# A change to a kernel

A Trainium2 kernel in Tile for eight cores. Each change is traced through the code before it is run; then its result is given, and at the end why.

## The inputs

From the reference program:

~~~python
D_MODEL = 2048
BATCH = 1
SEQ = 512
DEPTH = 1
MIX_WIDTH = D_MODEL
HG_DK = 128
HG_DV = 128
HG_HEADS = (MIX_WIDTH // 2) // HG_DV
HG_K = HG_HEADS * HG_DK
HG_V = HG_HEADS * HG_DV
GDN_DK = 128
GDN_DV = 128
GDN_HEADS = (MIX_WIDTH - HG_V) // GDN_DV
GDN_K = GDN_HEADS * GDN_DK
GDN_V = GDN_HEADS * GDN_DV
CONV_W = 4
CHUNK = 64
D_FF = 4 * D_MODEL
N_DIR = 2
EPS = 1e-6
IN_SPLITS = (HG_K, HG_K, HG_K, HG_V, HG_V,
             GDN_K, GDN_K, GDN_V, GDN_V,
             N_DIR * GDN_HEADS, N_DIR * GDN_HEADS)
IN_COLS = sum(IN_SPLITS)
kernel_name = "hymba_style_hgrn2_gated_deltanet_encoder_layer"
_first_inputs = setup_float32
_narrow_inputs = setup_float32
~~~

The reference program's inputs, by name, type and shape, before any split over the cores:

~~~text
x: bfloat16 [1, 512, 2048]
norm1_w: bfloat16 [1, 2048]
w_in: bfloat16 [1, 2048, 9248]
hg_lb_logits_fwd: bfloat16 [2, 1024]
hg_lb_logits_bwd: bfloat16 [2, 1024]
hg_norm_w: bfloat16 [1, 128]
gdn_conv_w: bfloat16 [1, 4, 3072]
gdn_a_log: bfloat16 [1, 2, 8]
gdn_dt_bias: bfloat16 [1, 2, 8]
gdn_norm_w: bfloat16 [1, 128]
w_out: bfloat16 [1, 2048, 2048]
norm2_w: bfloat16 [1, 2048]
w_mlp_in: bfloat16 [1, 2048, 8192]
w_mlp_out: bfloat16 [1, 8192, 2048]
final_norm_w: bfloat16 [2048]
~~~

## The kernel

This version passes the check below. Parts that the changes do not touch are left out, as marked.

~~~python
from contextlib import ExitStack
import numpy as np
import ml_dtypes
import concourse.bass as bass
import concourse.tile as tile
from concourse import mybir
ALL8 = ("core_a", "core_b", "hbm")
GROUPS = [list(range(8))]
BF = mybir.dt.bfloat16
F32 = mybir.dt.float32
U8 = mybir.dt.uint8
ACT = mybir.ActivationFunctionType
ALU = mybir.AluOpType
P, T, D, KT = 128, 512, 2048, 16
EPS = 1e-6
S_HQ, S_HFF, S_HFB, S_HI, S_HG, S_GQ, S_GK, S_GV, S_GZ = range(9)
def input_shard_spec():
    return {
        "hg_lb_logits_fwd": (None, ALL8),
        "hg_lb_logits_bwd": (None, ALL8),
        "gdn_a_log": (None, None, ALL8),
        "gdn_dt_bias": (None, None, ALL8),
        "norm2_w": (None, ALL8),
        "w_out": (None, None, ALL8),
        "w_mlp_in": (None, None, ALL8),
        "w_mlp_out": (None, None, ALL8),
        "final_norm_w": (ALL8,),
    }
def _const_bf():
    i = np.arange(P)
    ident = np.eye(P)
    s, t = i[:, None], i[None, :]
    neg_f = np.where(s <= t, 0.0, -1e9)
    neg_b = np.where(s >= t, 0.0, -1e9)
    tf, tb = s <= t, s >= t
    return np.concatenate([ident, neg_f, neg_b, tf, tb, ~tf, ~tb], 1).astype(ml_dtypes.bfloat16)
def _const_u8():
    r = np.arange(P)
    parts = []
    for l in range(7):
        sz = 1 << l
        cols = np.arange(P).reshape(-1, 2, sz)
        for kind in range(2):
            c = cols[:, 0 if kind == 0 else 1, :].reshape(-1)
            want = 1 if kind == 0 else 0
            m = ((r[:, None] // (2 * sz)) == (c[None, :] // (2 * sz))) & (((r[:, None] // sz) % 2) == want)
            parts.append(m)
    s, t = r[:, None], r[None, :]
    same = (s // 64) == (t // 64)
    parts.append(same & (s <= t))
    parts.append(same & (s >= t))
    return np.concatenate(parts, 1).astype(np.uint8)
def kernel(tc, ins, outs):
    nc = tc.nc
    out = outs[0]
    V, S, G, PE = nc.vector, nc.scalar, nc.gpsimd, nc.tensor
    cbf_np, cu_np = _const_bf(), _const_u8()
    cbf_d = nc.inline_tensor(cbf_np, name="cbf_tab")
    cu_d = nc.inline_tensor(cu_np, name="cu_tab")
    pid = nc.sync.partition_id()
    pid_v = nc.vector.partition_id()
    with ExitStack() as top:
        wp = top.enter_context(tc.sbuf_pool(name="wp", bufs=1))
        cp = top.enter_context(tc.sbuf_pool(name="cp", bufs=1))
        pp = top.enter_context(tc.psum_pool(name="pp", bufs=1))
        ph1 = ExitStack()
        winp = top.enter_context(tc.sbuf_pool(name="winp", bufs=1))
        cq = ph1.enter_context(tc.sbuf_pool(name="cq", bufs=1))
        xst = ExitStack()
        xp = xst.enter_context(tc.sbuf_pool(name="xp", bufs=1))
        NB = {"s": 3, "h": 2, "a": 1}
        def psg(name, shape=(P, 512), dt=F32, tag="s"):
            return pp.tile(list(shape), dt, name=name, tag=tag, bufs=NB[tag])
        def psm(name, shape=(P, 512), dt=F32):
            return pp.tile(list(shape), dt, name=name, tag="mm", bufs=2)
        S.preload_act_table_set("natural_log_exp_and_others")
        x = ins["x"]
        rows = cq.tile([64, P], BF, name="rows")
        S.dma_start(out=rows[0:16, :], in_=ins["norm1_w"][0, :].rearrange("(a b) -> a b", b=P))
        cbf = cp.tile([P, cbf_np.shape[1]], BF, name="cbf")
        nc.sync.dma_start(out=cbf[:, 0:128], in_=cbf_d[:, 0:128])
        xt = []
        def load_x(tt):
            t_ = xp.tile([P, D], BF, name=f"xt{tt}")
            nc.sync.dma_start(out=t_[:], in_=x[0, tt * P:(tt + 1) * P, :])
            xt.append(t_)
        for tt in range(4):
            load_x(tt)
        ident = cbf[:, 0:128]
        neg = [cbf[:, 128:256], cbf[:, 256:384]]
        w_in = ins["w_in"]
        wst = {}
        EV = KT * 256 + 32
        pair = {}
        def load_stream(si):
            n_ = len(wst)
            if n_ % 2 == 0:
                pair[0] = winp.tile([P, EV], BF, name=f"wpair{n_ // 2}", tag=f"pair{n_ // 2}")
            t_ = pair[0][:, (n_ % 2) * 2048:(n_ % 2) * 2048 + 2048].rearrange("p (k c) -> p k c", c=P)
            nc.sync.dma_start(out=t_, in_=w_in[0, :, bass.ds(pid * P + si * 1024, P)].rearrange("(k p) c -> p k c", p=P))
            wst[si] = t_
        wtok = winp.tile([P, KT, 160], BF, name="wtok", tag="wtok")
        nc.sync.dma_start(out=wtok[:, :, 0:128], in_=w_in[0, :, bass.ds(pid * P + S_HI * 1024, P)].rearrange("(k p) c -> p k c", p=P))
        nc.sync.dma_start(out=wtok[:, :, 128:160], in_=w_in[0, :, 9216:9248].rearrange("(k p) c -> p k c", p=P))
        load_stream(S_GK)
        scal = cq.tile([P, 4], BF, name="scal")
        nc.sync.dma_start(out=scal[:, 0:2], in_=ins["gdn_a_log"][0].rearrange("d h -> h d").partition_broadcast(P))
        nc.sync.dma_start(out=scal[:, 2:4], in_=ins["gdn_dt_bias"][0].rearrange("d h -> h d").partition_broadcast(P))
        nc.sync.dma_start(out=cbf[:, 128:], in_=cbf_d[:, 128:])
        rows2 = cq.tile([32, P], BF, name="rows2")
        for s_ in (1, 0, 2):
            nc.sync.dma_start(out=rows2[4 * s_:4 + 4 * s_, :], in_=ins["gdn_conv_w"][0, :, bass.ds(pid * P + s_ * 1024, P)])
        G.dma_start(out=rows2[12:14, :], in_=ins["norm2_w"][0, :].rearrange("(a b) -> a b", b=P))
        G.dma_start(out=rows2[14:15, :], in_=ins["hg_norm_w"][:, :])
        G.dma_start(out=rows2[15:16, :], in_=ins["gdn_norm_w"][:, :])
        G.dma_start(out=rows2[16:18, :], in_=ins["hg_lb_logits_fwd"][:, :])
        G.dma_start(out=rows2[18:20, :], in_=ins["hg_lb_logits_bwd"][:, :])
        load_stream(S_HFF)
        cu = cq.tile([P, cu_np.shape[1]], U8, name="cu")
        nc.sync.dma_start(out=cu[:], in_=cu_d[:, :])
        for si in (S_HFB, S_GQ, S_GV, S_HQ, S_GZ, S_HG):
            load_stream(si)
        wo = wp.tile([P, KT, 256], BF, name="wo")
        nc.sync.dma_start(out=wo[:], in_=ins["w_out"][0].rearrange("(k p) c -> p k c", p=P))
        xown = cp.tile([P, 4, 256], BF, name="xown")
        nc.sync.dma_start(out=xown[:], in_=x[0, :, bass.ds(pid * 256, 256)].rearrange("(a p) c -> p a c", p=P))
        w1 = wp.tile([P, KT, 1024], BF, name="w1", tag="w1")
        for h in range(4):
            nc.sync.dma_start(out=w1[:, 4 * h:4 * h + 4, :], in_=ins["w_mlp_in"][0, 512 * h:512 * h + 512, :].rearrange("(k p) c -> p k c", p=P))
        fnw = cp.tile([P, 256], BF, name="fnw")
        nc.sync.dma_start(out=fnw[:], in_=ins["final_norm_w"][0:256].partition_broadcast(P))
        tri = [cbf[:, 384:512], cbf[:, 512:640]]
        ntri = [cbf[:, 640:768], cbf[:, 768:896]]
        epsc = cp.tile([P, 2], F32, name="epsc")
        G.memset(epsc[:, 0:1], EPS)
        G.memset(epsc[:, 1:2], 128 * EPS)
        ones1 = cq.tile([P, P], BF, name="ones1")
        G.memset(ones1[:], 1.0)
        ones128 = cq.tile([P, P], BF, name="ones128")
        G.memset(ones128[:], 128.0)
        onesm = cp.tile([P, P], BF, name="onesm")
        G.memset(onesm[:], 1.0 / 128)
        zer = cq.tile([P, P], BF, name="zer")
        G.memset(zer[:], 0.0)
        rsF = cq.tile([P, T], BF, name="rsF")
        G.memset(rsF[:], 1.0)
        G.memset(rsF[:].rearrange("p (n c) -> p n c", c=64)[:, :, 0:1], 0.0)
        rsB = cq.tile([P, T], BF, name="rsB")
        G.memset(rsB[:], 1.0)
        G.memset(rsB[:].rearrange("p (n c) -> p n c", c=64)[:, :, 63:64], 0.0)
        rps = psg("rps", (P, 64), BF, "a")
        PE.transpose(rps[:, 0:16], rows[0:16, :], ident[0:16, 0:16])
        n1T = cq.tile([P, 16], F32, name="n1T")
        V.tensor_copy(n1T[:], rps[:, 0:16])
        def zero_bank(ap_):
            PE.matmul(ap_, zer[:], zer[:].unsqueeze(1).broadcast_to([P, 4, P]), start=True, stop=False, skip_group_check=True)
        ht = winp.tile([P, KT, T], BF, name="ht", tag="ht")
        ss1 = cp.tile([P, 4], F32, name="ss1")
        rstd1 = cp.tile([P, 4], F32, name="rstd1")
        junk = xp.tile([P, D], BF, name="junk")
        vhg = winp.tile([P, 4, P], BF, name="vhg")
        bg = winp.tile([P, 4, 4], F32, name="bg")
        pieces = ((0, 8, "s"), (8, 5, "h"))
        xps = {}
        def x_stats(tt):
            if tt == 0:
                S.activation(junk[:, 0:1024], xt[tt][:, 0:1024], ACT.Square, accum_out=ss1[:, tt:tt + 1])
                V.scalar_tensor_tensor(out=junk[:, 1024:2048], in0=xt[tt][:, 1024:2048], scalar=1.0, in1=xt[tt][:, 1024:2048],
                                       op0=ALU.mult, op1=ALU.mult, accum_out=rstd1[:, tt:tt + 1])
                V.tensor_tensor(out=ss1[:, tt:tt + 1], in0=ss1[:, tt:tt + 1], in1=rstd1[:, tt:tt + 1], op=ALU.add)
            else:
                S.activation(junk[:], xt[tt][:], ACT.Square, accum_out=ss1[:, tt:tt + 1])
            S.activation(rstd1[:, tt:tt + 1], ss1[:, tt:tt + 1], ACT.Ln, scale=1.0 / D, bias=epsc[:, 0:1])
            S.activation(rstd1[:, tt:tt + 1], rstd1[:, tt:tt + 1], ACT.Exp, scale=-0.5)
        def x_scale(tt):
            V.tensor_scalar(xt[tt][:], xt[tt][:], rstd1[:, tt:tt + 1], None, op0=ALU.mult)
        def x_tr(tt):
            for i_, (k0, nk, tag) in enumerate(pieces):
                ps = psg(f"xT{tt}{k0}", (P, nk, P), BF, tag)
                for j in range(nk):
                    PE.transpose(ps[:, j, :], xt[tt][:, (k0 + j) * P:(k0 + j + 1) * P], ident)
                xps[tt, i_] = ps
            if tt % 2 == 0:
                xps[tt // 2] = psm(f"xTs{tt // 2}", (P, 2, 3, P), BF)
            for j in range(3):
                PE.transpose(xps[tt // 2][:, tt % 2, j, :], xt[tt][:, (13 + j) * P:(14 + j) * P], ident)
        def x_ev(tt, i_):
            k0, nk, _ = pieces[i_]
            V.tensor_tensor(out=ht[:, k0:k0 + nk, tt * P:(tt + 1) * P], in0=xps[tt, i_][:],
                            in1=n1T[:, k0:k0 + nk].unsqueeze(2).broadcast_to([P, nk, P]), op=ALU.mult)
        def x_ev_act(hf):
            for j in range(3):
                S.activation(ht[:, 13 + j, hf * 256:hf * 256 + 256].rearrange("p (c t) -> p c t", c=2), xps[hf][:, :, j, :],
                             ACT.Copy, scale=n1T[:, 13 + j:14 + j])
        tkp = {}
        def tok_mm(tt):
            if tt % 2 == 0:
                tkp[tt // 2] = psg(f"tok{tt // 2}", (P, 2, 160), tag="ah"[tt // 2])
            for kt in range(KT):
                PE.matmul(tkp[tt // 2][:, tt % 2, :], ht[:, kt, tt * P:(tt + 1) * P], wtok[:, kt, :], start=kt == 0, stop=kt == KT - 1)
        def tok_ev(half):
            h2 = slice(half * 2, half * 2 + 2)
            V.tensor_copy(bg[:, h2, :].unsqueeze(3), tkp[half][:, :, 128:160].rearrange("p t (a h) -> p t a h", h=8)[:, :, :, bass.ds(pid_v, 1)])
            S.copy(vhg[:, h2, :], tkp[half][:, :, 0:128])
        with tc.manual_schedule(engines={mybir.EngineType.PE, mybir.EngineType.DVE, mybir.EngineType.Activation}):
            x_stats(0)
            x_scale(0)
            x_tr(0)
            x_stats(1)
            x_ev(0, 0)
            x_scale(1)
            x_ev(0, 1)
            x_tr(1)
            x_stats(2)
            x_ev(1, 0)
            x_scale(2)
            x_ev(1, 1)
            x_tr(2)
            x_stats(3)
            x_ev_act(0)
            x_scale(3)
            x_tr(3)
            x_ev(2, 0)
            x_ev(2, 1)
            x_ev_act(1)
            tok_mm(0)
            tok_mm(1)
            x_ev(3, 0)
            x_ev(3, 1)
            tok_ev(0)
        xst.close()
        sp = ph1.enter_context(tc.sbuf_pool(name="sp", bufs=1, reuse_waits="tile"))
        rp2 = psg("rp2", (P, 64), BF, "a")
        PE.transpose(rp2[:, 0:20], rows2[0:20, :], ident[0:20, 0:20])
        cols = cp.tile([P, 20], F32, name="cols")
        V.tensor_copy(cols[:], rp2[:, 0:20])
        n2T = cols[:, 12:14]
        hgn, gdnn = cols[:, 14:15], cols[:, 15:16]
        CL = -40.0
        def tmp(name, tag, bufs):
            return sp.tile([P, T], F32, name=name, tag=tag, bufs=bufs)
        def proj(si, name, tag, bufs):
            ps = psm(name)
            for kt in range(KT):
                PE.matmul(ps[:], wst[si][:, kt, :], ht[:, kt, :], start=kt == 0, stop=kt == KT - 1)
            u = tmp(name + "_u", tag, bufs)
            with tc.high_priority(2000):
                V.tensor_scalar(u[:], ps[:], CL, None, op0=ALU.max)
            return u
        dg = cq.tile([P, 12, P], BF, name="dg")
        for i in (4, 5, 6, 7, 0, 1, 2, 3, 8, 9, 10, 11):
            V.tensor_scalar(dg[:, i, :], ident, cols[:, i:i + 1], None, op0=ALU.mult)
        def conv_stream(si, name, cidx, outdt):
            ps = psm(name)
            for kt in range(KT):
                PE.matmul(ps[:], wst[si][:, kt, :], ht[:, kt, :], start=kt == 0, stop=kt == KT - 1)
            u = sp.tile([P, T + 3], BF, name=name + "_pad", tag="upad", bufs=2)
            G.memset(u[:, 0:2], 0.0)
            G.memset(u[:, T + 2:T + 3], 0.0)
            with tc.high_priority(2000):
                S.copy(u[:, 2:T + 2], ps[:])
            pc = psg(name + "_c", tag="a")
            for j in range(4):
                PE.matmul(pc[:], dg[:, cidx * 4 + j, :], u[:, j:j + T], start=j == 0, stop=j == 3)
            uc = tmp(name + "_uc", "tc", 4)
            e = tmp(name + "_e", "tc", 4)
            o = uc if outdt == F32 else sp.tile([P, T], outdt, name=name + "_s")
            with tc.high_priority(400):
                V.tensor_scalar(uc[:], pc[:], CL, None, op0=ALU.max)
                S.activation(e[:], uc[:], ACT.Exp, scale=-1.0)
                S.activation(e[:], e[:], ACT.Ln, bias=1.0)
                S.activation(e[:], e[:], ACT.Exp, scale=-1.0)
                V.tensor_tensor(out=o[:], in0=uc[:], in1=e[:], op=ALU.mult)
            return o, e
        def l2n(oe, name, ones, eps):
            o, rn = oe
            sq = sp.tile([P, T], BF, name=name + "_sq", tag="sq", bufs=2)
            S.activation(sq[:], o[:], ACT.Square)
            pn = psg(name + "_n", tag="a")
            PE.matmul(pn[:], ones[:], sq[:], start=True, stop=True)
            S.activation(rn[:], pn[:], ACT.Ln, bias=eps)
            S.activation(rn[:], rn[:], ACT.Exp, scale=-0.5)
            r = sp.tile([P, T], BF, name=name + "_nb")
            V.tensor_tensor(out=r[:], in0=o[:], in1=rn[:], op=ALU.mult)
            return r
        ks = conv_stream(S_GK, "gk", 1, F32)
        tok_mm(2)
        tok_mm(3)
        with tc.high_priority(2000):
            tok_ev(1)
        beta = sp.tile([P, 4, 2], F32, name="beta")
        V.tensor_scalar(beta[:], bg[:, :, 0:2], CL, None, op0=ALU.max)
        S.activation(beta[:], beta[:], ACT.Exp, scale=-1.0)
        S.activation(beta[:], beta[:], ACT.Ln, bias=1.0)
        S.activation(beta[:], beta[:], ACT.Exp, scale=-1.0)
        nbeta = sp.tile([P, 4, 2], F32, name="nbeta")
        V.tensor_scalar(nbeta[:], beta[:], -1.0, None, op0=ALU.mult)
        za = sp.tile([P, 4, 2], F32, name="za")
        V.tensor_tensor(out=za[:], in0=bg[:, :, 2:4], in1=scal[:, 2:4].unsqueeze(1).broadcast_to([P, 4, 2]), op=ALU.add)
        ab = sp.tile([P, 4, 2], F32, name="ab")
        V.scalar_tensor_tensor(out=ab[:], in0=za[:], scalar=-1.0, in1=za[:], op0=ALU.mult, op1=ALU.max)
        S.activation(ab[:], ab[:], ACT.Exp, scale=-1.0)
        S.activation(ab[:], ab[:], ACT.Ln, bias=1.0)
        sfp = sp.tile([P, 4, 2], F32, name="sfp")
        V.scalar_tensor_tensor(out=sfp[:], in0=za[:], scalar=0.0, in1=ab[:], op0=ALU.max, op1=ALU.add)
        ea = sp.tile([P, 2], F32, name="ea")
        S.activation(ea[:], scal[:, 0:2], ACT.Exp)
        g = sp.tile([P, 2, 4], F32, name="g")
        V.scalar_tensor_tensor(out=g[:].rearrange("p d c -> p c d"), in0=sfp[:], scalar=-1.0,
                               in1=ea[:].unsqueeze(1).broadcast_to([P, 4, 2]), op0=ALU.mult, op1=ALU.mult)
        g3 = sp.tile([P, 3, 8], BF, name="g3")
        gr = sp.tile([P, 2, 8], F32, name="gr")
        gv = g[:].rearrange("p d c -> p (d c)")
        V.tensor_copy(g3[:, 0, :], gv)
        V.tensor_tensor(out=gr[:, 0, :], in0=gv, in1=g3[:, 0, :], op=ALU.subtract)
        V.tensor_copy(g3[:, 1, :], gr[:, 0, :])
        V.tensor_tensor(out=gr[:, 1, :], in0=gr[:, 0, :], in1=g3[:, 1, :], op=ALU.subtract)
        V.tensor_copy(g3[:, 2, :], gr[:, 1, :])
        pcg = psg("pcg", (P, 2, 3, 4))
        for d in range(2):
            for i_, lh in enumerate((tri[d], ntri[d], ones1[:])):
                for k_ in range(3):
                    PE.matmul(pcg[:, d, i_, :], lh, g3[:, k_, d * 4:d * 4 + 4], start=k_ == 0, stop=k_ == 2)
        ngc = sp.tile([P, 2, 4], F32, name="ngc")
        V.tensor_scalar(ngc[:], pcg[:, :, 0, :], -1.0, None, op0=ALU.mult)
        ec = sp.tile([P, 2, 3, 4], F32, name="ec")
        S.activation(ec[:], pcg[:], ACT.Exp)
        egB, ET = [], []
        for d in range(2):
            pb = psg(f"gcB{d}", (P, 4, P))
            for c in range(4):
                for k_ in range(3):
                    PE.matmul(pb[:, c, :], g3[:, k_, d * 4 + c:d * 4 + c + 1].broadcast_to([P, P]), tri[d], start=c + k_ == 0, stop=False, skip_group_check=True)
            e_ = sp.tile([P, T], BF, name=f"egB{d}")
            S.activation(e_[:], pb[:].rearrange("p c t -> p (c t)"), ACT.Exp)
# ... lines 336 to 338 left out
            et = sp.tile([P, 4, P], BF, name=f"ET{d}")
# ... lines 340 to 343 left out
        xn2T = cp.tile([P, 2, 4, P], BF, name="xn2T")
        idf2 = cp.tile([P, P], F32, name="idf2")
# ... lines 346 to 350 left out
        for d in range(2):
            n_ = sp.tile([P, 4, P], BF, name=f"nat{d}")
# ... lines 353 to 358 left out
        kT = sp.tile([P, 4, P], BF, name="kT")
        S.copy(kT[:], pk[:])
        kd, kst = [], []
        for d in range(2):
            a_ = sp.tile([P, 4, P], BF, name=f"kd{d}")
            G.tensor_tensor(out=a_[:], in0=kT[:], in1=ec[:, d, 0, :].unsqueeze(2).broadcast_to([P, 4, P]), op=ALU.mult)
            b_ = sp.tile([P, 4, P], BF, name=f"kst{d}")
# ... lines 366 to 368 left out
        X, Z, Y = [], [], []
        for d in range(2):
            x_ = sp.tile([P, 4, P], BF, name=f"X{d}")
            z_ = sp.tile([P, 4, P], BF, name=f"Z{d}")
            y_ = sp.tile([P, 4, P], BF, name=f"Y{d}")
# ... lines 374 to 378 left out
            Y.append(y_)
        def colsel(t_, l, par):
            sz = 1 << l
            return t_[:].rearrange("p c (j b s) -> p (c j) b s", b=2, s=sz)[:, :, par, :]
        def lmask(l, kind):
            m = cu[:, (l * 2 + kind) * 64:(l * 2 + kind) * 64 + 64]
            return m
        def mview(ap_, l):
            return ap_.rearrange("p c (j s) -> p (c j) s", s=1 << l)
        cum = cq.tile([P, 14, 4, 64], U8, name="cum")
        G.tensor_copy(cum[:], cu[:, 0:896].rearrange("p (a b) -> p a b", b=64).unsqueeze(2).broadcast_to([P, 14, 4, 64]))
        def halfc(t_, l, par):
            return t_.rearrange("p (j b s) -> p j b s", b=2, s=1 << l)[:, :, par, :]
        for d in range(2):
# ... lines 393 to 422 left out
        dl = sp.tile([P, 2], F32, name="dl")
        V.tensor_tensor(out=dl[:], in0=cols[:, 16:20:2], in1=cols[:, 17:20:2], op=ALU.subtract)
        V.tensor_scalar(dl[:], dl[:], CL, None, op0=ALU.max)
        lbt = sp.tile([P, 2], F32, name="lbt")
        S.activation(lbt[:], dl[:], ACT.Exp, scale=-1.0)
        S.activation(lbt[:], lbt[:], ACT.Ln, bias=1.0)
        nlk = sp.tile([P, 2], F32, name="nlk")
        V.scalar_tensor_tensor(out=nlk[:], in0=dl[:], scalar=-1.0, in1=lbt[:], op0=ALU.mult, op1=ALU.subtract)
# ... lines 431 to 434 left out
        for d, si in ((0, S_HFF), (1, S_HFB)):
# ... lines 436 to 452 left out
        vs, _ = conv_stream(S_GV, "gv", 2, BF)
# ... lines 454 to 458 left out
        for d in range(2):
            qk_ = sp.tile([P, 4, P], BF, name=f"qkT{d}")
            V.tensor_tensor(out=qk_[:], in0=pQ[:], in1=ET[d][:], op=ALU.mult)
            qkT.append(qk_)
            qe_ = sp.tile([P, T], BF, name=f"qe{d}")
# ... lines 464 to 468 left out
        vt = sp.tile([P, 4, P], BF, name="vt")
        S.copy(vt[:], pv[:])
        pw, nw = [], []
        for d in range(2):
# ... lines 473 to 475 left out
            n_ = sp.tile([P, 4, P], BF, name=f"nw{d}")
# ... lines 477 to 482 left out
        vn = [sp.tile([P, 4, P], BF, name=f"vn{d}") for d in range(2)]
# ... lines 484 to 487 left out
        for step in range(4):
            for d in range(2):
# ... lines 490 to 495 left out
                def omm(lh, rh):
                    cnt_o[c] += 1
                    PE.matmul(po[:, c, :], lh, rh, start=step + d == 0, stop=cnt_o[c] == (4 if c in (1, 2) else 3), skip_group_check=True)
                if step > 0:
                    omm(Sb[d][:], qe[d][:, c * P:(c + 1) * P])
                if step < 3:
                    pkv = psg(f"pkv{step}{d}", (P, P), tag="a")
                    PE.matmul(pkv[:], kst[d][:, c, :], vn[d][:, c, :], start=True, stop=True)
                    sb_ = sp.tile([P, P], BF, name=f"S{step}{d}", tag=f"S{d}", bufs=2)
# ... lines 505 to 516 left out
        for d in range(2):
# ... lines 518 to 526 left out
            fx = sp.tile([P, 48], F32, name=f"fx{d}")
# ... lines 528 to 537 left out
            k_ = sp.tile([P, T], BF, name=f"kx{d}")
            S.activation(k_[:], m_[:], ACT.Exp, scale=-1.0, bias=nlk[:, d:d + 1])
            k4 = k_[:].rearrange("p (n c) -> p n c", c=32)
            ks_ = sp.tile([P, T], BF, name=f"ksx{d}", tag="ksx", bufs=1)
            G.tensor_tensor(out=ks_[:].rearrange("p (n c) -> p n c", c=32), in0=k4, in1=fx[:, 16:32].unsqueeze(2).broadcast_to([P, 16, 32]), op=ALU.mult)
            ko = sp.tile([P, 8, 32], BF, name=f"ko{d}", tag="ko", bufs=2)
# ... lines 544 to 550 left out
            kt_ = sp.tile([P, 4, P], BF, name=f"kxT{d}")
# ... lines 552 to 557 left out
            sr = sp.tile([P, 8, P], BF, name=f"Sref{d}")
            U = None
            for n in rng:
                kv = kvp[n % 2][:, n // 2, :]
                nx = n + 1 if d == 0 else n - 1
                u_ = sp.tile([P, P], F32, name=f"U{d}{n}", tag=f"U{d}", bufs=2)
# ... lines 564 to 568 left out
                U = u_
# ... lines 570 to 574 left out
        for d in range(2):
# ... lines 576 to 578 left out
            q_ = sp.tile([P, T], BF, name=f"qx{d}")
            V.scalar_tensor_tensor(out=q_[:], in0=uq[:], scalar=scale_q, in1=df[:], op0=ALU.mult, op1=ALU.mult)
            q4 = q_[:].rearrange("p (n c) -> p n c", c=32)
            qi = sp.tile([P, T], BF, name=f"qi{d}")
# ... lines 583 to 594 left out
            a_ = sp.tile([P, 4, P], BF, name=f"aT{d}")
            G.memset(a_[:], 0.0)
            V.copy_predicated(a_[:], cu[:, 896 + d * 128:1024 + d * 128].unsqueeze(1).broadcast_to([P, 4, P]), pa[:])
            aT.append(a_)
        poh = psg("po_hg", tag="h")
        zero_bank(poh[:].rearrange("p (c t) -> p c t", c=4))
        for p4 in range(4):
# ... lines 602 to 609 left out
        mixh = [cp.tile([P, 2, P], BF, name=f"mixh{h}") for h in range(2)]
        mixg = [cp.tile([P, 2, P], BF, name=f"mixg{h}") for h in range(2)]
        HSEL = [slice(1, 3), slice(0, 4, 3)]
        def c4(t_):
            return t_.rearrange("p (c t) -> p c t", c=4)
        def norm_stat(po_ap, name, ptag):
            sq = sp.tile([P, T], BF, name=name + "_osq", tag="sq", bufs=2)
            S.activation(sq[:], po_ap, ACT.Square)
            pn = psg(name + "_on", tag=ptag)
            PE.matmul(pn[:], onesm[:], sq[:], start=True, stop=True)
            rn = tmp(name + "_orn", "tn", 2)
            S.activation(rn[:], pn[:], ACT.Ln, bias=epsc[:, 0:1])
            return rn
        def gate_h(ps_ap, u, L, w, nw_, h):
            uh, Lh, wh = c4(u[:])[:, HSEL[h], :], c4(L[:])[:, HSEL[h], :], c4(w[:])[:, HSEL[h], :]
            with tc.high_priority(1000):
                V.tensor_scalar(uh, ps_ap, CL, None, op0=ALU.max)
                S.activation(Lh, uh, ACT.Exp, scale=-1.0)
                S.activation(Lh, Lh, ACT.Ln, bias=1.0)
                V.tensor_scalar(wh, uh, nw_, None, op0=ALU.mult)
        def norm_end(po_ap, rn, L, w, dst, h):
            rh = c4(rn[:])[:, HSEL[h], :]
            V.scalar_tensor_tensor(out=rh, in0=rh, scalar=0.5, in1=c4(L[:])[:, HSEL[h], :], op0=ALU.mult, op1=ALU.add)
            S.activation(rh, rh, ACT.Exp, scale=-1.0)
            wh = c4(w[:])[:, HSEL[h], :]
            V.tensor_tensor(out=wh, in0=c4(po_ap)[:, HSEL[h], :], in1=wh, op=ALU.mult)
            V.tensor_tensor(out=dst, in0=wh, in1=rh, op=ALU.mult)
        pog = po[:].rearrange("p c t -> p (c t)")
# ... lines 638 to 640 left out
        gL = sp.tile([P, T], F32, name="gz_L")
        gw = ug
        ps = psm("gz")
        for kt in range(KT):
            PE.matmul(ps[:], wst[S_GZ][:, kt, :], ht[:, kt, :], start=kt == 0, stop=kt == KT - 1)
        for h in range(2):
            gate_h(c4(ps[:])[:, HSEL[h], :], ug, gL, gw, gdnn, h)
            norm_end(pog, rng_, gL, gw, mixg[h][:], h)
        uh_ = tmp("hg_u", "tg", 2)
        hL = sp.tile([P, T], F32, name="hg_L")
        hw = uh_
        for h in range(2):
            ps = psm(f"hg{h}", (P, 2, P))
            for kt in range(KT):
                PE.matmul(ps[:], wst[S_HG][:, kt, :], c4(ht[:, kt, :])[:, HSEL[h], :], start=kt == 0, stop=kt == KT - 1)
            gate_h(ps[:], uh_, hL, hw, hgn, h)
            norm_end(poh[:], rnh, hL, hw, mixh[h][:], h)
        ph1.close()
        sp = top.enter_context(tc.sbuf_pool(name="s2", bufs=1, reuse_waits="tile"))
        w2h = winp.tile([P, 2, 16, 256], BF, name="w2h", tag="ht")
        w2 = [w2h[:, 0], w2h[:, 1]] + [sp.tile([P, 16, 256], BF, name=f"w2_{h}")[:] for h in (2, 3)]
        def load_w2(h, eng):
            w2v = ins["w_mlp_out"][0].rearrange("(r f p) c -> p f r c", r=8, p=P)
            return [eng.dma_start(out=w2[h][:, 8 * j:8 * j + 8, :], in_=w2v[:, 2 * h + j, :, :]) for j in range(2)]
        ex = [winp.tile([P, EV], BF, name=f"ex1_{j}", tag=f"pair{j}") for j in range(2)]
        evg, evh = [[ex[j][:, h * 2048:(h + 1) * 2048].rearrange("p (r c t) -> p r c t", r=8, c=2) for h in range(2)] for j in range(2)]
        ev2 = [winp.tile([P, EV], BF, name=f"ev2_{h}", tag=f"pair{2 + h}")[:, 0:4096].rearrange("p (r j c t) -> p r j c t", r=8, j=2, c=2) for h in range(2)]
        x2 = sp.tile([P, 4, 256], F32, name="x2")
        ss2 = sp.tile([P, 4], F32, name="ss2")
        HT = [(1, 2), (0, 3)]
        ops = {}
        ssg = cp.tile([P, 8, 8], BF, name="ssg")
        x2s = [cp.tile([P, 2, 2, P], BF, name=f"x2s{h}") for h in range(2)]
        with tc.collective(replica_groups=GROUPS, shared_outs=[*evg, *evh, *ev2, ssg[:]], sems=7) as cc:
            for h in range(2):
                inc = cc.remote_dma_broadcast_einops(evg[h], mixg[h][:], remote_sem=cc.sems[h], repeat="R p c t -> S p R c t")
                cc.wait_inc(cc.sems[h], inc, acquire=[evg[h]])
            for h in range(2):
                inc = cc.remote_dma_broadcast_einops(evh[h], mixh[h][:], remote_sem=cc.sems[2 + h], repeat="R p c t -> S p R c t")
                cc.wait_inc(cc.sems[2 + h], inc, acquire=[evh[h]])
            for part in range(2):
                for h in range(2):
                    src = (evg, evh)[part][h]
                    for j in range(2):
                        if part == 0:
                            ops[h, j] = psg(f"op{h}{j}", (P, 2, P), tag="a" if h + j == 2 else "s")
                        for r in range(8):
                            PE.matmul(ops[h, j][:], wo[:, 8 * (1 - part) + r, j * P:(j + 1) * P], src[:, r, :, :],
                                      start=part == 0 and r == 0, stop=part == 1 and r == 7)
            for h in range(2):
                for j in range(2):
                    V.scalar_tensor_tensor(out=x2s[h][:, j, :, :], in0=ops[h, j][:], scalar=n2T[:, j:j + 1], in1=xn2T[:, j, HSEL[h], :], op0=ALU.mult, op1=ALU.add)
                inc = cc.remote_dma_broadcast_einops(ev2[h], x2s[h][:], remote_sem=cc.sems[4 + h], repeat="R p j c t -> S p R j c t")
                cc.wait_inc(cc.sems[4 + h], inc, acquire=[ev2[h]])
            with tc.issue_after(cc.last_trigger.ins):
                for h in range(4):
                    load_w2(h, G)
            for h in range(2):
                ox = sp.tile([P, 2, 2, P], F32, name=f"ox{h}", tag="ox", bufs=2)
                for j in range(2):
                    S.copy(ox[:, j], ops[h, j][:])
                for i_, tt in enumerate(HT[h]):
                    px = psg(f"x2T{tt}", (P, 2, P), tag="h")
                    for j in range(2):
                        PE.transpose(px[:, j, :], ox[:, j, i_, :], idf2[:])
                    V.tensor_tensor(out=x2[:, tt, :], in0=px[:].rearrange("p j c -> p (j c)"), in1=xown[:, tt, :], op=ALU.add)
                    jk2 = sp.tile([P, 256], F32, name=f"jk2{tt}", tag="jk2", bufs=2)
                    S.activation(jk2[:], x2[:, tt, :], ACT.Square, accum_out=ss2[:, tt:tt + 1])
            sss = cp.tile([P, 8], BF, name="sss")
            V.tensor_copy(sss[:, 0:4], ss2[:])
            V.tensor_tensor(out=sss[:, 4:8], in0=ss2[:], in1=sss[:, 0:4], op=ALU.subtract)
            inc = cc.remote_dma_broadcast_einops(ssg[:], sss[:], remote_sem=cc.sems[6], repeat="R p a -> S p R a")
            cc.wait_inc(cc.sems[6], inc, acquire=[ssg[:]])
        sst = sp.tile([P, 4], F32, name="sst")
        r2 = sp.tile([P, 4], F32, name="r2")
        hid = winp.tile([P, EV], BF, name="hid", tag="pair0")[:, 0:4096].rearrange("p (a b c) -> p a b c", a=2, b=8)
        hidg = [sp.tile([P, 8, 2, 256], BF, name=f"hidg{q_}")[:] for q_ in range(7)]
        hidg.append(winp.tile([P, EV], BF, name="hidg7", tag="pair1")[:, 0:4096].rearrange("p (a b c) -> p a b c", a=8, b=2))
        with tc.collective(replica_groups=GROUPS, shared_outs=hidg, sems=8) as cc:
            for h in range(2):
                for f in range(8):
# ... lines 722 to 724 left out
                    rl = sp.tile([P, 256], F32, name=f"rl{h}{f}", tag="rl", bufs=2)
                    S.activation(rl[:], ps[:].rearrange("p c t -> p (c t)"), ACT.Relu)
                    V.tensor_tensor(out=hid[:, h, f, :], in0=rl[:], in1=rl[:], op=ALU.mult)
                    if f % 2:
                        q_ = h * 4 + f // 2
                        inc = cc.remote_dma_broadcast_einops(hidg[q_], hid[:, h, f - 1:f + 1, :], remote_sem=cc.sems[q_], repeat="R p f t -> S p R f t")
                        cc.wait_inc(cc.sems[q_], inc, acquire=[hidg[q_]])
            V.reduce_sum(sst[:], ssg[:].rearrange("p r (h t) -> p t r h", h=2), axis=mybir.AxisListType.XY)
            V.tensor_scalar(r2[:], sst[:], 1.0 / D, EPS, op0=ALU.mult, op1=ALU.add)
            V.reciprocal(r2[:], r2[:])
        fint = wp.tile([P, 4, 8, 258], BF, name="fint", tag="w1")
        ET_ = mybir.EngineType
        with tc.collective(replica_groups=GROUPS, shared_outs=[fint[:]], sems=4) as cc, \
                tc.manual_schedule(engines={ET_.PE, ET_.DVE, ET_.Activation}):
            def mlp_out(n_, tt):
# ... lines 740 to 746 left out
                y = sp.tile([P, 256], F32, name=f"y{tt}", tag="y", bufs=2)
                V.scalar_tensor_tensor(out=y[:], in0=ps[:], scalar=r2[:, tt:tt + 1], in1=x2[:, tt, :], op0=ALU.mult, op1=ALU.add)
                fs = sp.tile([P, 258], BF, name=f"fs{tt}", tag="fs", bufs=4)
                jk = sp.tile([P, 256], F32, name=f"jk{tt}", tag="jk2", bufs=2)
                sf = sp.tile([P, 2], F32, name=f"sf{tt}", tag="sf", bufs=2)
# ... lines 752 to 755 left out
                inc = cc.remote_dma_broadcast_einops(fint[:, n_], fs[:], remote_sem=cc.sems[n_], repeat="R p c -> S p R c")
                cc.wait_inc(cc.sems[n_], inc, acquire=[fint[:, n_]])
            def final(n_, tt):
                rf = sp.tile([P, 1], F32, name=f"rf{tt}", tag="rf", bufs=2)
                V.reduce_sum(rf[:], fint[:, n_, :, 256:258], axis=mybir.AxisListType.XY)
                S.activation(rf[:], rf[:], ACT.Ln, scale=1.0 / D, bias=epsc[:, 0:1])
                S.activation(rf[:], rf[:], ACT.Exp, scale=-0.5)
                o_ = sp.tile([P, 8, 256], BF, name=f"o{tt}", tag="o", bufs=2)
                V.tensor_scalar(o_[:, 0:4, :], fint[:, n_, 0:4, 0:256], rf[:, 0:1], None, op0=ALU.mult)
                S.activation(o_[:, 4:8, :], fint[:, n_, 4:8, 0:256], ACT.Copy, scale=rf[:, 0:1])
                nc.sync.dma_start(out=out[0, tt * P:(tt + 1) * P, 0:1024], in_=o_[:, 0:4, :].rearrange("p r c -> p (r c)"))
                nc.sync.dma_start(out=out[0, tt * P:(tt + 1) * P, 1024:2048], in_=o_[:, 4:8, :].rearrange("p r c -> p (r c)"))
# ... lines 768 to 774 left out
~~~

## The check

Each version is built for the chip and then run in the instruction-level simulator with its race detector on. The run must end, and the outputs must be finite and agree with the reference within bounds. A version can fail by a data race, a semaphore race, a deadlock, NaN or inf, wrong values, a read of memory that it has not written, or a refusal by the build. The simulator fills memory that was never written with NaN and refuses most reads of bytes that still belong to an earlier tile. Tile gives a tile its slot at its first write; tiles of one tag take their slots in the order in which the code first writes them, while other ready work may be reordered; a deadlock over slots is found when the kernel is built.

## Change 1, to the kernel above

~~~diff
--- before.py
+++ after.py
@@ -73,19 +73,15 @@
             return pp.tile(list(shape), dt, name=name, tag=tag, bufs=NB[tag])
         def psm(name, shape=(P, 512), dt=F32):
             return pp.tile(list(shape), dt, name=name, tag="mm", bufs=2)
-        S.preload_act_table_set("natural_log_exp_and_others")
         x = ins["x"]
         rows = cq.tile([64, P], BF, name="rows")
+        cbf = cp.tile([P, cbf_np.shape[1]], BF, name="cbf")
+        S.dma_start(out=cbf[:, 0:128], in_=cbf_d[:, 0:128])
         S.dma_start(out=rows[0:16, :], in_=ins["norm1_w"][0, :].rearrange("(a b) -> a b", b=P))
-        cbf = cp.tile([P, cbf_np.shape[1]], BF, name="cbf")
-        nc.sync.dma_start(out=cbf[:, 0:128], in_=cbf_d[:, 0:128])
-        xt = []
-        def load_x(tt):
-            t_ = xp.tile([P, D], BF, name=f"xt{tt}")
-            nc.sync.dma_start(out=t_[:], in_=x[0, tt * P:(tt + 1) * P, :])
-            xt.append(t_)
-        for tt in range(4):
-            load_x(tt)
+        S.preload_act_table_set("natural_log_exp_and_others")
+        xq = xp.tile([P, 1024], BF, name="xq")
+        for f in range(2):
+            nc.sync.dma_start(out=xq[64 * f:64 * f + 64, :], in_=x[0, bass.ds(pid * 64, 64), 1024 * f:1024 * f + 1024])
         ident = cbf[:, 0:128]
         neg = [cbf[:, 128:256], cbf[:, 256:384]]
         w_in = ins["w_in"]
@@ -115,20 +111,6 @@
         G.dma_start(out=rows2[15:16, :], in_=ins["gdn_norm_w"][:, :])
         G.dma_start(out=rows2[16:18, :], in_=ins["hg_lb_logits_fwd"][:, :])
         G.dma_start(out=rows2[18:20, :], in_=ins["hg_lb_logits_bwd"][:, :])
-        load_stream(S_HFF)
-        cu = cq.tile([P, cu_np.shape[1]], U8, name="cu")
-        nc.sync.dma_start(out=cu[:], in_=cu_d[:, :])
-        for si in (S_HFB, S_GQ, S_GV, S_HQ, S_GZ, S_HG):
-            load_stream(si)
-        wo = wp.tile([P, KT, 256], BF, name="wo")
-        nc.sync.dma_start(out=wo[:], in_=ins["w_out"][0].rearrange("(k p) c -> p k c", p=P))
-        xown = cp.tile([P, 4, 256], BF, name="xown")
-        nc.sync.dma_start(out=xown[:], in_=x[0, :, bass.ds(pid * 256, 256)].rearrange("(a p) c -> p a c", p=P))
-        w1 = wp.tile([P, KT, 1024], BF, name="w1", tag="w1")
-        for h in range(4):
-            nc.sync.dma_start(out=w1[:, 4 * h:4 * h + 4, :], in_=ins["w_mlp_in"][0, 512 * h:512 * h + 512, :].rearrange("(k p) c -> p k c", p=P))
-        fnw = cp.tile([P, 256], BF, name="fnw")
-        nc.sync.dma_start(out=fnw[:], in_=ins["final_norm_w"][0:256].partition_broadcast(P))
         tri = [cbf[:, 384:512], cbf[:, 512:640]]
         ntri = [cbf[:, 640:768], cbf[:, 768:896]]
         epsc = cp.tile([P, 2], F32, name="epsc")
@@ -154,80 +136,63 @@
         V.tensor_copy(n1T[:], rps[:, 0:16])
         def zero_bank(ap_):
             PE.matmul(ap_, zer[:], zer[:].unsqueeze(1).broadcast_to([P, 4, P]), start=True, stop=False, skip_group_check=True)
-        ht = winp.tile([P, KT, T], BF, name="ht", tag="ht")
-        ss1 = cp.tile([P, 4], F32, name="ss1")
-        rstd1 = cp.tile([P, 4], F32, name="rstd1")
-        junk = xp.tile([P, D], BF, name="junk")
+        hts = [winp.tile([P, 8, 4, 2, 64], BF, name=f"ht{a}", tag=f"ht{a}") for a in range(2)]
+        KO = [f * 8 + a * 4 + j for a in range(2) for j in range(4) for f in range(2)]
+        def hk(kt):
+            return hts[(kt % 8) // 4][:, :, kt % 4, kt // 8, :]
+        pairf = cq.tile([P, P], F32, name="pairf")
+        for q_ in range(2):
+            G.tensor_copy(pairf[:, 64 * q_:64 * q_ + 64], ident[:, 0:64])
+            G.tensor_tensor(out=pairf[:, 64 * q_:64 * q_ + 64], in0=pairf[:, 64 * q_:64 * q_ + 64], in1=ident[:, 64:128], op=ALU.add)
+        ss1 = cp.tile([P, 2], F32, name="ss1")
+        rstd1 = cp.tile([P, 1], F32, name="rstd1")
+        junk = xp.tile([P, 1024], BF, name="junk")
         vhg = winp.tile([P, 4, P], BF, name="vhg")
         bg = winp.tile([P, 4, 4], F32, name="bg")
-        pieces = ((0, 8, "s"), (8, 5, "h"))
-        xps = {}
-        def x_stats(tt):
-            if tt == 0:
-                S.activation(junk[:, 0:1024], xt[tt][:, 0:1024], ACT.Square, accum_out=ss1[:, tt:tt + 1])
-                V.scalar_tensor_tensor(out=junk[:, 1024:2048], in0=xt[tt][:, 1024:2048], scalar=1.0, in1=xt[tt][:, 1024:2048],
-                                       op0=ALU.mult, op1=ALU.mult, accum_out=rstd1[:, tt:tt + 1])
-                V.tensor_tensor(out=ss1[:, tt:tt + 1], in0=ss1[:, tt:tt + 1], in1=rstd1[:, tt:tt + 1], op=ALU.add)
-            else:
-                S.activation(junk[:], xt[tt][:], ACT.Square, accum_out=ss1[:, tt:tt + 1])
-            S.activation(rstd1[:, tt:tt + 1], ss1[:, tt:tt + 1], ACT.Ln, scale=1.0 / D, bias=epsc[:, 0:1])
-            S.activation(rstd1[:, tt:tt + 1], rstd1[:, tt:tt + 1], ACT.Exp, scale=-0.5)
-        def x_scale(tt):
-            V.tensor_scalar(xt[tt][:], xt[tt][:], rstd1[:, tt:tt + 1], None, op0=ALU.mult)
-        def x_tr(tt):
-            for i_, (k0, nk, tag) in enumerate(pieces):
-                ps = psg(f"xT{tt}{k0}", (P, nk, P), BF, tag)
-                for j in range(nk):
-                    PE.transpose(ps[:, j, :], xt[tt][:, (k0 + j) * P:(k0 + j + 1) * P], ident)
-                xps[tt, i_] = ps
-            if tt % 2 == 0:
-                xps[tt // 2] = psm(f"xTs{tt // 2}", (P, 2, 3, P), BF)
-            for j in range(3):
-                PE.transpose(xps[tt // 2][:, tt % 2, j, :], xt[tt][:, (13 + j) * P:(14 + j) * P], ident)
-        def x_ev(tt, i_):
-            k0, nk, _ = pieces[i_]
-            V.tensor_tensor(out=ht[:, k0:k0 + nk, tt * P:(tt + 1) * P], in0=xps[tt, i_][:],
-                            in1=n1T[:, k0:k0 + nk].unsqueeze(2).broadcast_to([P, nk, P]), op=ALU.mult)
-        def x_ev_act(hf):
-            for j in range(3):
-                S.activation(ht[:, 13 + j, hf * 256:hf * 256 + 256].rearrange("p (c t) -> p c t", c=2), xps[hf][:, :, j, :],
-                             ACT.Copy, scale=n1T[:, 13 + j:14 + j])
+        hs = [xp.tile([P, 4, 2, 64], BF, name=f"hs{a}") for a in range(2)]
         tkp = {}
         def tok_mm(tt):
             if tt % 2 == 0:
                 tkp[tt // 2] = psg(f"tok{tt // 2}", (P, 2, 160), tag="ah"[tt // 2])
-            for kt in range(KT):
-                PE.matmul(tkp[tt // 2][:, tt % 2, :], ht[:, kt, tt * P:(tt + 1) * P], wtok[:, kt, :], start=kt == 0, stop=kt == KT - 1)
+            for kt in KO:
+                PE.matmul(tkp[tt // 2][:, tt % 2, :], hk(kt)[:, 2 * tt:2 * tt + 2, :], wtok[:, kt, :], start=kt == KO[0], stop=kt == KO[-1])
         def tok_ev(half):
             h2 = slice(half * 2, half * 2 + 2)
             V.tensor_copy(bg[:, h2, :].unsqueeze(3), tkp[half][:, :, 128:160].rearrange("p t (a h) -> p t a h", h=8)[:, :, :, bass.ds(pid_v, 1)])
             S.copy(vhg[:, h2, :], tkp[half][:, :, 0:128])
-        with tc.manual_schedule(engines={mybir.EngineType.PE, mybir.EngineType.DVE, mybir.EngineType.Activation}):
-            x_stats(0)
-            x_scale(0)
-            x_tr(0)
-            x_stats(1)
-            x_ev(0, 0)
-            x_scale(1)
-            x_ev(0, 1)
-            x_tr(1)
-            x_stats(2)
-            x_ev(1, 0)
-            x_scale(2)
-            x_ev(1, 1)
-            x_tr(2)
-            x_stats(3)
-            x_ev_act(0)
-            x_scale(3)
-            x_tr(3)
-            x_ev(2, 0)
-            x_ev(2, 1)
-            x_ev_act(1)
-            tok_mm(0)
-            tok_mm(1)
-            x_ev(3, 0)
-            x_ev(3, 1)
-            tok_ev(0)
+        with tc.collective(replica_groups=GROUPS, shared_outs=[hts[0][:], hts[1][:]], sems=2) as cc:
+            S.activation(junk[:, 0:512], xq[:, 0:512], ACT.Square, accum_out=ss1[:, 0:1])
+            V.scalar_tensor_tensor(out=junk[:, 512:1024], in0=xq[:, 512:1024], scalar=1.0, in1=xq[:, 512:1024],
+                                   op0=ALU.mult, op1=ALU.mult, accum_out=ss1[:, 1:2])
+            pss = psg("pss", (P, 1), tag="h")
+            for a in range(2):
+                PE.matmul(pss[:], pairf[:], ss1[:, a:a + 1], start=a == 0, stop=a == 1)
+            S.activation(rstd1[:], pss[:], ACT.Ln, scale=1.0 / D, bias=epsc[:, 0:1])
+            S.activation(rstd1[:], rstd1[:], ACT.Exp, scale=-0.5)
+            V.tensor_scalar(xq[:, 0:512], xq[:, 0:512], rstd1[:, 0:1], None, op0=ALU.mult)
+            V.tensor_scalar(xq[:, 512:1024], xq[:, 512:1024], rstd1[:, 0:1], None, op0=ALU.mult)
+            for a in range(2):
+                pst = psg(f"xT{a}", (P, 4, 2, 64), BF, "s")
+                for j in range(4):
+                    PE.transpose(pst[:, j].rearrange("p f t -> p (f t)"), xq[:, (a * 4 + j) * P:(a * 4 + j + 1) * P], ident)
+                V.tensor_tensor(out=hs[a][:], in0=pst[:], in1=n1T[:].rearrange("p (f j) -> p j f", f=2)[:, a * 4:a * 4 + 4, :].unsqueeze(3).broadcast_to([P, 4, 2, 64]), op=ALU.mult)
+                inc = cc.remote_dma_broadcast_einops(hts[a][:], hs[a][:], remote_sem=cc.sems[a], repeat="R p j f t -> S p R j f t")
+                cc.wait_inc(cc.sems[a], inc, acquire=[hts[a][:]])
+            with tc.issue_after(cc.last_trigger.ins):
+                load_stream(S_HFF)
+                cu = cq.tile([P, cu_np.shape[1]], U8, name="cu")
+                nc.sync.dma_start(out=cu[:], in_=cu_d[:, :])
+                for si in (S_HFB, S_GQ, S_GV, S_HQ, S_GZ, S_HG):
+                    load_stream(si)
+                wo = wp.tile([P, KT, 256], BF, name="wo")
+                nc.sync.dma_start(out=wo[:], in_=ins["w_out"][0].rearrange("(k p) c -> p k c", p=P))
+                xown = cp.tile([P, 4, 256], BF, name="xown")
+                nc.sync.dma_start(out=xown[:], in_=x[0, :, bass.ds(pid * 256, 256)].rearrange("(a p) c -> p a c", p=P))
+                w1 = wp.tile([P, KT, 1024], BF, name="w1", tag="w1")
+                for h in range(4):
+                    nc.sync.dma_start(out=w1[:, 4 * h:4 * h + 4, :], in_=ins["w_mlp_in"][0, 512 * h:512 * h + 512, :].rearrange("(k p) c -> p k c", p=P))
+                fnw = cp.tile([P, 256], BF, name="fnw")
+                nc.sync.dma_start(out=fnw[:], in_=ins["final_norm_w"][0:256].partition_broadcast(P))
         xst.close()
         sp = ph1.enter_context(tc.sbuf_pool(name="sp", bufs=1, reuse_waits="tile"))
         rp2 = psg("rp2", (P, 64), BF, "a")
@@ -241,8 +206,8 @@
             return sp.tile([P, T], F32, name=name, tag=tag, bufs=bufs)
         def proj(si, name, tag, bufs):
             ps = psm(name)
-            for kt in range(KT):
-                PE.matmul(ps[:], wst[si][:, kt, :], ht[:, kt, :], start=kt == 0, stop=kt == KT - 1)
+            for kt in KO:
+                PE.matmul(ps[:], wst[si][:, kt, :], hk(kt), start=kt == KO[0], stop=kt == KO[-1])
             u = tmp(name + "_u", tag, bufs)
             with tc.high_priority(2000):
                 V.tensor_scalar(u[:], ps[:], CL, None, op0=ALU.max)
@@ -252,8 +217,8 @@
             V.tensor_scalar(dg[:, i, :], ident, cols[:, i:i + 1], None, op0=ALU.mult)
         def conv_stream(si, name, cidx, outdt):
             ps = psm(name)
-            for kt in range(KT):
-                PE.matmul(ps[:], wst[si][:, kt, :], ht[:, kt, :], start=kt == 0, stop=kt == KT - 1)
+            for kt in KO:
+                PE.matmul(ps[:], wst[si][:, kt, :], hk(kt), start=kt == KO[0], stop=kt == KO[-1])
             u = sp.tile([P, T + 3], BF, name=name + "_pad", tag="upad", bufs=2)
             G.memset(u[:, 0:2], 0.0)
             G.memset(u[:, T + 2:T + 3], 0.0)
@@ -284,6 +249,10 @@
             V.tensor_tensor(out=r[:], in0=o[:], in1=rn[:], op=ALU.mult)
             return r
         ks = conv_stream(S_GK, "gk", 1, F32)
+        tok_mm(0)
+        tok_mm(1)
+        with tc.high_priority(2000):
+            tok_ev(0)
         tok_mm(2)
         tok_mm(3)
         with tc.high_priority(2000):
@@ -641,8 +610,8 @@
         gL = sp.tile([P, T], F32, name="gz_L")
         gw = ug
         ps = psm("gz")
-        for kt in range(KT):
-            PE.matmul(ps[:], wst[S_GZ][:, kt, :], ht[:, kt, :], start=kt == 0, stop=kt == KT - 1)
+        for kt in KO:
+            PE.matmul(ps[:], wst[S_GZ][:, kt, :], hk(kt), start=kt == KO[0], stop=kt == KO[-1])
         for h in range(2):
             gate_h(c4(ps[:])[:, HSEL[h], :], ug, gL, gw, gdnn, h)
             norm_end(pog, rng_, gL, gw, mixg[h][:], h)
@@ -651,14 +620,14 @@
         hw = uh_
         for h in range(2):
             ps = psm(f"hg{h}", (P, 2, P))
-            for kt in range(KT):
-                PE.matmul(ps[:], wst[S_HG][:, kt, :], c4(ht[:, kt, :])[:, HSEL[h], :], start=kt == 0, stop=kt == KT - 1)
+            for kt in KO:
+                PE.matmul(ps[:].rearrange("p a (b t) -> p a b t", b=2), wst[S_HG][:, kt, :], hk(kt).rearrange("p (a b) t -> p a b t", b=2)[:, HSEL[h]],
+                          start=kt == KO[0], stop=kt == KO[-1])
             gate_h(ps[:], uh_, hL, hw, hgn, h)
             norm_end(poh[:], rnh, hL, hw, mixh[h][:], h)
         ph1.close()
         sp = top.enter_context(tc.sbuf_pool(name="s2", bufs=1, reuse_waits="tile"))
-        w2h = winp.tile([P, 2, 16, 256], BF, name="w2h", tag="ht")
-        w2 = [w2h[:, 0], w2h[:, 1]] + [sp.tile([P, 16, 256], BF, name=f"w2_{h}")[:] for h in (2, 3)]
+        w2 = [winp.tile([P, 16, 256], BF, name=f"w2_{h}", tag=f"ht{h}")[:] for h in range(2)] + [sp.tile([P, 16, 256], BF, name=f"w2_{h}")[:] for h in (2, 3)]
         def load_w2(h, eng):
             w2v = ins["w_mlp_out"][0].rearrange("(r f p) c -> p f r c", r=8, p=P)
             return [eng.dma_start(out=w2[h][:, 8 * j:8 * j + 8, :], in_=w2v[:, 2 * h + j, :, :]) for j in range(2)]
~~~

### Trace

1. The hunks in order.
 - Head: `cbf[:, 0:128]` and `rows` now load from the scalar queue, and the table preload follows them. Four `xt` tiles become one `xq` [128,1024], loaded as two 64-row halves from row `pid * 64`.
 - The late loads (HFF to HG, `cu`, `wo`, `xown`, `w1`, `fnw`) move below the norm.
 - `ht` (16 KiB, tag `ht`) becomes `hts[0..1]` (tags `ht0`, `ht1`). New names are `KO`, `hk`, `pairf`, `hs`, and `ss1` and `rstd1` in smaller shapes. The manual schedule is replaced by a collective with 2 semaphores.
 - `proj`, `conv_stream`, gz, hg and `tok_mm` read `hk(kt)` in `KO` order.
 - `tok_mm(0)`, `tok_mm(1)` and `tok_ev(0)` move behind the GK stream.
 - `w2[0]` and `w2[1]` take tags `ht0` and `ht1`.

2. Does `xq` cover x once? Core 0 loads tokens 0..63, core 3 loads 192..255, core 7 loads 448..511. Partition 64f+i holds token pid*64+i and features 1024f..1024f+1023. Eight cores times 64 tokens is 512. Both halves write distinct partitions and all 128 are filled.

3. Is the sum of squares whole? `ss1[:, 0:1]` is written by the scalar engine from columns 0:512, and `ss1[:, 1:2]` by the vector engine from 512:1024; the `junk` columns are disjoint too. Each partition then holds half of its token's features. `pairf[:, 64q:64q+64]` is ident columns 0:64 plus columns 64:128, so column m has ones at rows m%64 and m%64+64. The matmul `pairf.T @ ss1` gives partition 5 the sum of partitions 5 and 69, and partition 69 the same. Two matmuls (`start=a == 0`, `stop=a == 1`) add the two columns into `pss`. Both operands are fp32 and the output is one fp32 column. The scale `1.0 / D` with D=2048 fits the full sum.

4. Is `pairf` legal and written in time? `G.tensor_copy` and `G.tensor_tensor` use only SBUF. The Trainium skill bars GPSIMD from PSUM alone, and `ident` is in `cbf`. The ident columns come from the scalar-queue load, on which Tile places the waits. The second G operation reads the same partitions that the first wrote, and Tile orders that pair as well.

5. Feature order after the transposes. For a=1, j=2 the block is columns 768..895 of `xq`; the transpose puts feature p of it on partition p, with columns f*64+i. The true index is 1024f+768+p, so kt = 8f+6. The weight view `"p (f j) -> p j f"` sliced 4:8 gives column f*8+4+j = 8f+6, so it matches. First trip a=0, j=0: kt 0 and 8. Last a=1, j=3: kt 7 and 15. `pst` has 4*2*64 bf16 elements, 1024 bytes, within one bank. The vector multiply has one PSUM input and one SBUF input, and writes SBUF bf16.

6. Does `hk` invert that layout? kt=14: `(14 % 8) // 4` = 1, `14 % 4` = 2, `14 // 8` = 1, that is a=1, j=2, f=1, as in step 5. `hts[a]` is [P, R, j, f, 64]; `repeat="R p j f t -> S p R j f t"` puts the sender's rank at R, so R*64+t is the token. The result is [P,8,64] with step 512 elements, in token order. `KO` is 0,8,1,9,2,10,3,11,4,12,5,13,6,14,7,15: all 16 once, with start at 0 and stop at 15.

7. Shapes at the matmuls. `tok_mm(1)` takes R slots 2..3, tokens 128..255, as a stationary operand of 2*64 = 128 columns against 160 moving columns. `proj` writes `ps[:]` [P,512] from a moving [P,8,64], 512 elements in equal order. Could the build object to two free dims in the stationary operand, or to unequal ranks? An operand is a start address with step/count pairs up to 4-D, and a stationary 2x64 pattern fits. The Trainium skill does not say that ranks must match. In hg the output is viewed [P,2,2,64] and the moving operand is `[:, HSEL[h]]` of [P,4,2,64], also [P,2,2,64]; h=1 takes chunks 0 and 3 as before. The rank question remains a residual risk, with no printed line showing a refusal.

8. PSUM slots. Tag "a" (one slot) runs `rps`, `rp2`, `gk_c`, `tok0`, then later tiles. Each one's reader (`n1T`, `cols`, `uc`, `tok_ev(0)`) needs nothing from a later "a" tile. `gk_c` needs `dg` from `cols`, hence `rp2`, which comes before it. Tag "h" runs `pss`, `tok1`; tag "s" runs `xT0`, `xT1`. No cycle appears. `tok0` holds two accumulations in one bank, tt=0 then tt=1; the second one's start clears bits only after the first has finished, since PE matmuls complete in order.

9. Removed blocks and moved loads. The manual schedule fixed only issue order; data waits are generated by Tile. Do the delayed loads feed the first collective? The trigger needs `hs`, hence `xq`, `cbf[:, 0:128]`, `norm1_w`, `epsc`, `pairf`, all issued before it. `wtok`, GK, `scal`, `cbf[:, 128:]` and `rows2` also stay earlier. `load_stream(S_HFF)` is still the second call, so `pair[0]` and the slot numbering hold. No load waits for the collective while the collective waits for it.

10. Arrival and reuse of `hts`. On `ht0`/`ht1` nothing is written before the broadcasts. The readers follow `cc.wait_inc(cc.sems[a], inc, acquire=[hts[a][:]])`, one semaphore per half, so an increment of half 1 cannot satisfy half 0. `w2_0` is 16*256*2 = 8192 bytes and `hts[0]` is 8*4*2*64*2 = 8192, so the slots agree; the `load_w2` writes wait for the last hg matmul through the tag.

11. Source lifetime: `hs` lies in `xp`, and `xst.close()` frees it for `sp`. Could an `sp` tile overwrite `hs` while a peer copy still reads? The wait on incoming data does not by itself show that outgoing reads ended. The other sources lie in `cp`, `winp` or a four-slot `fs`, so this is the newest pattern. The broadcast takes `hs[a][:]` as a tile operand, however, a tile's release depends on all its accessors, and `sp` is opened with `reuse_waits="tile"`. The printed lines thus give a tracked reader; nothing shows it untracked.

12. Space: `winp` is unchanged, `xp` shrinks from 20 KiB to about 6 KiB, and `cq` grows by 512 bytes. The full total cannot be formed from the printed parts, and the growth is small. The left-out lines are not changed by the diff; whether any of them names `ht` or `rstd1` is not visible.

13. Weighing. Index maps, accumulation flags, slots and load order all close. The riskiest new access is the broadcast's read of `hs` before `sp` reuses its bytes, closed by accessor-based release with `reuse_waits="tile"`. Next is the build's acceptance of the [P,2,64] stationary operand and the unequal ranks. No fault was followed to a failure, so the version is expected to pass.

Verdict before the run: it passes the check (chance of passing: 73 in 100).

### Result

The version was refused by the build.

~~~text
AssertionError: matmul: the stationary operand (lhsT) lowers to [[4096, 128], [512, 2], [1, 64]], which must be a [K, M] pattern with exactly one free dimension (got 3 dims including the partition dim); slice or rearrange lhsT so its free dims merge (the compiler back end: "RHS AP can only have one free dimension")
~~~

## Trying a fix

Step 7 found this fault and weighed it too low. The message's lhsT `[[4096, 128], [512, 2], [1, 64]]` is `hk(kt)[:, 2 * tt:2 * tt + 2, :]` in `tok_mm`: two 64-token blocks, 512 elements apart. A repair must supply stationary operands with one free dimension; taking one block per matmul keeps the broadcast layout.

~~~diff
--- before.py
+++ after.py
@@ -155,6 +155,7 @@
             if tt % 2 == 0:
                 tkp[tt // 2] = psg(f"tok{tt // 2}", (P, 2, 160), tag="ah"[tt // 2])
-            for kt in KO:
-                PE.matmul(tkp[tt // 2][:, tt % 2, :], hk(kt)[:, 2 * tt:2 * tt + 2, :], wtok[:, kt, :], start=kt == KO[0], stop=kt == KO[-1])
+            for b_ in range(2):
+                for kt in KO:
+                    PE.matmul(tkp[tt // 2][64 * b_:64 * b_ + 64, tt % 2, :], hk(kt)[:, 2 * tt + b_, :], wtok[:, kt, :], start=kt == KO[0], stop=kt == KO[-1])
         def tok_ev(half):
             h2 = slice(half * 2, half * 2 + 2)
~~~

Each stationary operand becomes [P,64] with step 1. Block 0 fills output partitions 0..63 and block 1 fills 64..127, so token order is kept. The two groups use different quadrants and run one after the other, so neither start clears the other's bits. New risk is the build's handling of an output starting at partition 64, which is a legal column tile. Faults hidden behind the refusal, in the collective or in reuse of `hs`, weigh more. Chance of passing: 75 in 100.

The patched version passed the check.

The run confirms that 64-column stationary operands and outputs starting at partition 64 build and give right values; the patched version was not run on a chip. It cures the fault for the check and keeps the broadcast and its layout. It gives up the count: `tok_mm` now issues 32 matmuls per call instead of 16. Laying `hts` out with sender and token adjacent is another place to mend, untested here. The first sentence of this section says "Step 7 found this fault"; step 7 raised the question but answered that the pattern "fits".

## Why change 1 failed

The deciding rule comes from the message: a matmul's stationary operand has exactly one free dimension. With an inner step of 1 and both counts above 1, as here, two free dimensions merge only where the outer step equals the length of the inner run, here 64. Before the change, `ht[:, kt, tt * P:(tt + 1) * P]` was 128 adjacent columns, and that protected `tok_mm`. The other `hk` uses are moving operands, to which the message's rule does not apply.

On a chip. The build refuses this version, so no program exists and nothing reaches a chip.

The trace in hindsight. Step 7 went wrong. It asked the right question, computed "2*64 = 128 columns", and closed it with "a stationary 2x64 pattern fits", because an operand may hold up to 4-D step/count pairs. The Trainium skill's page on SBUF gives that layout for operands in general; the build sets a narrower rule for `lhsT`. The count was checked, but the strides were not tested for merging, although step 6 had already given the step of 512. The diff had replaced one run by two, a change of operand form worth treating as open.

Step 13 kept this as its second risk but ranked it below the lifetime of `hs`, which the patched version still allocates in `xp`. The unequal ranks in step 7 concerned the moving operand and the output, and the patched version passes with them. Step 10 says readers follow `wait_inc`; more exactly, `wait_inc` itself holds no engine, and this core's later accesses of the `acquire=` buffers wait for the count.

To carry over. When a change relays out a buffer that also serves as a matmul's `lhsT`, write out the step and count of each remaining dimension and check that the free ones merge into a single dimension; a right total of columns is not enough.
